# A change to a kernel

A Trainium2 kernel in Tile. Each change is traced through the code before it is run; then its result is given, and at the end why.

## The inputs

From the reference program:

~~~python
D_MODEL = 1024
BATCH = 1
SEQ = 512
DEPTH = 1
N_ATTN_HEADS = 8
HEAD_DIM = 64
ATTN_WIDTH = N_ATTN_HEADS * HEAD_DIM
CONV_GROUPS = 8
CONV_WIDTH = 512
CONV_K = 3
D_FF = 4 * D_MODEL
PLE_DIM = 256
Q_BLOCK = 128
EPS = 1e-6
SPLIT_SIZES = (ATTN_WIDTH, ATTN_WIDTH, ATTN_WIDTH, CONV_WIDTH, CONV_WIDTH, CONV_WIDTH, D_MODEL, D_MODEL)
SPLIT_POINTS = tuple(int(v) for v in np.cumsum(SPLIT_SIZES)[:-1])
D_IN = sum(SPLIT_SIZES)
kernel_name = 'hybrid_stickbreak_shortconv_block'
_drawn_inputs = setup_inputs
def setup_inputs(seed: int = 0) -> dict:
    key = jax.random.key(seed)
    ks = jax.random.split(key, 20)
    f32 = jnp.float32
    def nrm(k, shape, fan_in):
        return jax.random.normal(k, shape, f32) * (fan_in ** -0.5)
    def gain(k, shape):
        return jnp.ones(shape, f32) + 0.05 * jax.random.normal(k, shape, f32)
    return {
        'x': jax.random.normal(ks[0], (BATCH, SEQ, D_MODEL), f32),
        'p': jax.random.normal(ks[1], (DEPTH, BATCH, SEQ, PLE_DIM), f32),
        'g_pre_mix': gain(ks[2], (DEPTH, D_MODEL)),
        'w_in': nrm(ks[3], (DEPTH, D_MODEL, D_IN), D_MODEL),
        'b_gate': 0.1 * jax.random.normal(ks[4], (DEPTH, 2 * D_MODEL), f32),
        'w_conv': nrm(ks[5], (DEPTH, CONV_K, CONV_WIDTH), CONV_K),
        'w_attn_out': nrm(ks[6], (DEPTH, ATTN_WIDTH, D_MODEL), ATTN_WIDTH),
        'w_conv_out': nrm(ks[7], (DEPTH, CONV_WIDTH, D_MODEL), CONV_WIDTH),
        'w_o': nrm(ks[8], (DEPTH, D_MODEL, D_MODEL), D_MODEL),
        'g_post_mix': gain(ks[9], (DEPTH, D_MODEL)),
        'g_pre_mlp': gain(ks[10], (DEPTH, D_MODEL)),
        'w_up': nrm(ks[11], (DEPTH, D_MODEL, D_FF), D_MODEL),
        'w_down': nrm(ks[12], (DEPTH, D_FF, D_MODEL), D_FF),
        'g_post_mlp': gain(ks[13], (DEPTH, D_MODEL)),
        'g_ple': gain(ks[14], (DEPTH, D_MODEL)),
        'w_ple_gate': nrm(ks[15], (DEPTH, D_MODEL, D_MODEL), D_MODEL),
        'w_ple_proj': nrm(ks[16], (DEPTH, PLE_DIM, D_MODEL), PLE_DIM),
    }
def setup_inputs(seed=0):
    import zlib
    import numpy as np
    out = dict(_drawn_inputs(seed))
    spreads = {}
    factors = {'g_ple': 23.681}
    for name, (base, spread) in spreads.items():
        noise = np.random.default_rng([zlib.crc32(name.encode()), seed]).standard_normal(out[name].shape)
        drawn = base * np.exp(spread * noise) if base else spread * noise
        out[name] = __import__('jax').numpy.asarray(drawn.astype(out[name].dtype))
    for name, factor in factors.items():
        out[name] = (out[name] * factor).astype(out[name].dtype)
    return out
~~~

## The kernel

This version passes the check below.

~~~python
from contextlib import ExitStack
import concourse.bass as bass
import concourse.tile as tile
from concourse import mybir
from concourse.masks import make_identity
from concourse._compat import with_exitstack
F32 = mybir.dt.float32
F32R = mybir.dt.float32r
BF16 = mybir.dt.bfloat16
AF = mybir.ActivationFunctionType
ALU = mybir.AluOpType
PE = mybir.EngineType.PE
SP = mybir.EngineType.SP
P = 128
S = 512
D = 1024
NT = S // P
NK = D // P
H = 8
DH = 64
FF = 4096
NJ = FF // P // 2
EPS = 1e-6
CUTS = [[slice(0, 512), slice(512, 1024)]] * 3 + [[slice(0, 512), slice(512, 768), slice(768, 1024)]]
BLK = {3: (0, 512), 2: (512, 384), 0: (896, 128), 1: (1024, 256)}
WBLK = {0: (0, 512), 1: (512, 384), 3: (896, 128), 2: (1024, 256)}
@with_exitstack
def hybrid_block(ctx, tc, x, p, g_pre_mix, w_in, b_gate, w_conv, w_attn_out, w_conv_out, w_o,
                 g_post_mix, g_pre_mlp, w_up, w_down, g_post_mlp, g_ple, w_ple_gate, w_ple_proj, out):
    nc = tc.nc
    ctx.enter_context(tc.manual_schedule(engines={PE, SP}))
    x = x[0]
    out = out[0]
    p = p[0]
    w_in, w_conv, w_attn_out, w_conv_out = w_in[0], w_conv[0], w_attn_out[0], w_conv_out[0]
    w_o, w_up, w_down, w_pg, w_pp = w_o[0], w_up[0], w_down[0], w_ple_gate[0], w_ple_proj[0]
    big = ctx.enter_context(tc.tile_pool(name="big", bufs=16))
    wts = ctx.enter_context(tc.tile_pool(name="wts", bufs=13))
    raws = ctx.enter_context(tc.tile_pool(name="raws", bufs=4))
    tmp = ctx.enter_context(tc.tile_pool(name="tmp", bufs=5))
    gbp = ctx.enter_context(tc.tile_pool(name="gbp", bufs=2))
    one = ctx.enter_context(tc.tile_pool(name="one", bufs=1))
    sml = ctx.enter_context(tc.tile_pool(name="sml", bufs=8))
    psp = ctx.enter_context(tc.tile_pool(name="psp", bufs=8, space=bass.MemoryType.PSUM))
    sums = ctx.enter_context(tc.tile_pool(name="sums", bufs=1, space=bass.MemoryType.DRAM))
    def bigt(shape, dt=F32R, name="big"):
        return big.tile(shape, dt, tag="big", name=name)
    def bank():
        return psp.tile([P, 512], F32, tag="ps", name="ps")
    def tm(dt=F32):
        return tmp.tile([P, 512], dt, tag="tmp", name="tmp")
    def split(hi, lo, src):
        nc.scalar.copy(hi, src)
        nc.vector.tensor_tensor(lo, src, hi.bitcast(F32), op=ALU.subtract)
    def weights(loads, shape):
        raw = raws.tile(shape, F32, tag="raw", name="raw")
        for sel, src in loads(raw):
            nc.sync.dma_start(sel, src)
        lo = wts.tile(shape, F32R, tag="w", name="wlo")
        hi = wts.tile(shape, F32R, tag="w", name="whi")
        half = shape[1] // 2
        for sl in (slice(0, half), slice(half, 2 * half)):
            split(hi[:, sl], lo[:, sl], raw[:, sl])
        return hi, lo
    def w4(dt=F32):
        return wts.tile([P, 2, 512], dt, tag="w", name="w4")
    def wcols(w, c0):
        src = w[:, c0:c0 + P].rearrange("(k p) m -> p k m", p=P)
        return weights(lambda t: [(t, src)], [P, NK, P])
    def wrow(w, k):
        return weights(lambda t: [(t, w[k * P:(k + 1) * P, :])], [P, D])
    def mm3(ps, lh, ll, rh, rl, start, stop, onto=False):
        nc.tensor.matmul(ps, lh, rh, start=start, stop=False, skip_group_check=onto)
        nc.tensor.matmul(ps, lh, rl, start=False, stop=False, skip_group_check=onto)
        nc.tensor.matmul(ps, ll, rh, start=False, stop=stop, skip_group_check=onto)
    def proj(w, xs, nk=NK, k0=0):
        ps = bank()
        for k in range(nk):
            xh, xl = xs(k)
            mm3(ps, w[0][:, k0 + k], w[1][:, k0 + k], xh, xl, k == 0, k == nk - 1)
        return ps
    ident = one.tile([P, P], F32, name="ident")
    make_identity(nc, ident)
    mhalf = one.tile([P, 1], F32, name="mhalf")
    nc.gpsimd.memset(mhalf, -0.5)
    junk = one.tile([P, D], BF16, name="junk")
    cols = one.tile([P, 28], F32, name="cols")
    gcol = one.tile([P, NK], F32, name="gcol")
    def gain(g):
        t = gbp.tile([P, D], F32, tag="gb", name="gb")
        nc.sync.dma_start(t, g.broadcast_to([P, D]))
        return t
    def rstd_of(parts):
        ss = []
        for a in parts:
            s = sml.tile([P, 1], F32, tag="ss", name="ss")
            nc.scalar.activation(junk[:, 0:a.shape[-1]], a, AF.Square, scale=1.0 / 32.0, accum_out=s)
            ss.append(s)
        m = sml.tile([P, 1], F32, tag="ms", name="ms")
        if len(ss) == 1:
            nc.vector.tensor_scalar(m, ss[0], EPS, None, op0=ALU.add)
        else:
            nc.vector.scalar_tensor_tensor(m, ss[0], EPS, ss[1], op0=ALU.add, op1=ALU.add)
        r = sml.tile([P, 1], F32, tag="rs", name="rs")
        nc.gpsimd.tensor_tensor(r, m, mhalf, op=ALU.pow)
        return r
    def transposed2(dst, hn, t):
        tok = slice(t * P, (t + 1) * P)
        for g in range(2):
            ps = bank()
            for i in range(4):
                nc.tensor.transpose(ps[:, i * P:(i + 1) * P], hn[g][:, i * P:(i + 1) * P], ident)
            split(dst[0][g][:, :, tok], dst[1][g][:, :, tok], ps.rearrange("p (a b) -> p a b", b=P))
    def hpair(name):
        return ([bigt([P, 4, S], name=name + "h") for _ in range(2)],
                [bigt([P, 4, S], name=name + "l") for _ in range(2)])
    def mov(hp):
        return lambda k: (hp[0][k // 4][:, k % 4, :], hp[1][k // 4][:, k % 4, :])
    xin = [bigt([P, 2, D], F32, "xin") for _ in range(2)]
    vr = [bigt([P, 4, 512], F32, "vr") for _ in range(2)]
    vw = ([bigt([P, 4, 512], name="vh") for _ in range(2)], [bigt([P, 4, 512], name="vl") for _ in range(2)])
    def load_x(t):
        nc.sync.dma_start(xin[t // 2][:, t % 2, :], x[t * P:(t + 1) * P, :])
    def load_v(i):
        nc.sync.dma_start(vr[i // 2][:, 2 * (i % 2):2 * (i % 2) + 2, :],
                          w_in[i * 256:(i + 1) * 256, 1024:1536].rearrange("(k p) m -> p k m", p=P))
    def split_v(i):
        split(vw[0][i // 4][:, i % 4], vw[1][i // 4][:, i % 4], vr[i // 4][:, i % 4])
    load_x(0)
    grow = one.tile([8, P], F32, name="grow")
    nc.sync.dma_start(grow, g_pre_mix.rearrange("o (a b) -> (o a) b", b=P))
    load_x(1)
    for i in range(4):
        load_v(i)
    load_x(2)
    load_x(3)
    crow = one.tile([28, P], F32, name="crow")
    nc.sync.dma_start(crow[0:16, :], b_gate.rearrange("o (a b) -> (o a) b", b=P))
    nc.sync.dma_start(crow[16:28, :], w_conv.rearrange("o (a b) -> (o a) b", b=P))
    nc.scalar.activation(cols[:, 0:1], mhalf, AF.Sigmoid)
    warm = bank()
    def warmup(n):
        for _ in range(n):
            nc.tensor.transpose(warm[:, 0:P], ident, ident)
    h1 = hpair("h1")
    v2 = [bigt([P, 2, H, P], name="v2") for _ in range(2)]
    def head_scale(t, r):
        xt = xin[t // 2][:, t % 2, :]
        for hf in range(2):
            cs = slice(hf * 512, (hf + 1) * 512)
            done = nc.vector.tensor_scalar(xt[:, cs], xt[:, cs], r, None, op0=ALU.mult)
        return done
    def head_turn(t):
        xt = xin[t // 2][:, t % 2, :]
        ps = []
        for g in range(2):
            ps.append(bank())
            for i in range(4):
                k = 4 * g + i
                nc.tensor.transpose(ps[g][:, i * P:(i + 1) * P], xt[:, k * P:(k + 1) * P], ident)
        return ps
    def head_split(t, ps, ks):
        tok = slice(t * P, (t + 1) * P)
        for k in ks:
            g, i = k // 4, k % 4
            hi, lo = h1[0][g][:, i, tok], h1[1][g][:, i, tok]
            pk = ps[g][:, i * P:(i + 1) * P]
            nc.scalar.activation(hi, pk, AF.Copy, scale=gcol[:, k:k + 1])
            nc.vector.scalar_tensor_tensor(lo, pk, gcol[:, k:k + 1], hi.bitcast(F32), op0=ALU.mult, op1=ALU.subtract)
    def v_mm(t, ps, k):
        tok = slice(t * P, (t + 1) * P)
        mm3(ps, h1[0][k // 4][:, k % 4, tok], h1[1][k // 4][:, k % 4, tok],
            vw[0][k // 4][:, k % 4, :], vw[1][k // 4][:, k % 4, :], k == 0, k == NK - 1)
    def v_out(t, ps):
        split(v2[t // 2][:, t % 2, :, 0:DH], v2[t // 2][:, t % 2, :, DH:P], ps.rearrange("p (h d) -> p h d", d=DH))
    warmup(14)
    pc = bank()
    nc.tensor.transpose(pc[:, 0:8], grow, ident[0:8, 0:8])
    warmup(8)
    xs = [xin[t // 2][:, t % 2, :] for t in range(NT)]
    rs = {0: rstd_of([xs[0]])}
    nc.scalar.copy(gcol, pc[:, 0:8])
    scaled = head_scale(0, rs[0])
    with tc.issue_after(scaled.ins):
        rs[1] = rstd_of([xs[1]])
    ps0 = head_turn(0)
    head_split(0, ps0, range(0, 4))
    split_v(0)
    head_scale(1, rs[1])
    vps = [bank(), bank()]
    v_mm(0, vps[0], 0)
    ps1 = head_turn(1)
    split_v(1)
    head_split(1, ps1, range(0, 2))
    head_split(0, ps0, range(4, 6))
    head_split(1, ps1, range(2, 4))
    v_mm(0, vps[0], 1)
    for k in range(2):
        v_mm(1, vps[1], k)
    for k in range(2, NK):
        split_v(k)
        if k == 2:
            head_split(1, ps1, range(4, 6))
        if k == 3:
            for t in range(2):
                head_split(t, [ps0, ps1][t], range(6, 8))
        if k == 4:
            rs[2] = rstd_of([xs[2]])
            head_scale(2, rs[2])
        if k == 6:
            ps2 = head_turn(2)
        if k == 7:
            head_split(2, ps2, range(8))
            rs[3] = rstd_of([xs[3]])
            head_scale(3, rs[3])
        for t in range(2):
            v_mm(t, vps[t], k)
    for t in range(2):
        v_out(t, vps[t])
    for t in range(2, NT):
        ps = bank()
        for k in range(NK):
            if t == 2 and k == 4:
                head_split(3, head_turn(3), range(8))
            v_mm(t, ps, k)
        v_out(t, ps)
    pc = bank()
    nc.tensor.transpose(pc[:, 0:28], crow, ident[0:28, 0:28])
    nc.scalar.copy(cols, pc[:, 0:28])
    hx = mov(h1)
    wd = w_down.rearrange("(h j p) n -> j h p n", h=2, p=P)
    wsum = [sums.tile([P, 4, 2, 512], F32, name=f"wsum{i}") for i in range(NJ // 2)]
    unsaved = []
    def save_sums():
        while unsaved:
            dst, src = unsaved.pop(0)
            nc.sync.dma_start(dst, src)
    made = iter(range(NJ))
    def make_sums():
        save_sums()
        j = next(made)
        q = []
        for h in range(2):
            t = w4()
            nc.sync.dma_start(t, wd[j][h].rearrange("p (c n) -> p c n", c=2))
            q += [t[:, 0], t[:, 1]]
        dst = wsum[j // 2][:, :, j % 2, :]
        o = [w4(), w4()]
        t1, t2, t3, t4 = (o[i // 2][:, i % 2] for i in range(4))
        for r, x_, y_ in ((t1, q[1], q[0]), (t2, q[3], t1), (t3, q[3], q[1]), (t4, q[2], t2)):
            nc.gpsimd.tensor_tensor(r, x_, y_, op=ALU.subtract)
        unsaved.extend([(dst[:, 0:2], o[0]), (dst[:, 2:4], o[1])])
    def proj_q(j):
        a, b = st = [bigt([P, 3, S], name="st") for _ in range(2)]
        ps = proj(wcols(w_in, j * P), hx)
        nc.scalar.copy(a[0:64, 0], ps[0:64])
        nc.vector.tensor_tensor(a[64:128, 0], ps[0:64], a[0:64, 0].bitcast(F32), op=ALU.subtract)
        nc.scalar.copy(b[64:128, 0], ps[64:128])
        nc.vector.tensor_tensor(b[0:64, 0], ps[64:128], b[64:128, 0].bitcast(F32), op=ALU.subtract)
        return st
    def proj_k(j, st):
        ps = proj(wcols(w_in, 512 + j * P), hx)
        for s_, r, o in ((st[0], slice(0, 64), slice(64, 128)), (st[1], slice(64, 128), slice(0, 64))):
            for d in (r, o):
                nc.scalar.copy(s_[d, 1], ps[r])
                nc.vector.tensor_tensor(s_[d, 2], ps[r], s_[r, 1].bitcast(F32), op=ALU.subtract)
    def scores(st):
        beta = bigt([P, 1280], F32, "beta")
        keep = bigt([P, 1280], F32, "keep")
        for group in ((3,), (2, 0), (1,)):
            ps = bank()
            base = BLK[group[0]][0]
            for qb in group:
                c0, n = BLK[qb]
                c0 -= base
                lhs = st[:, 0, qb * P:(qb + 1) * P]
                nc.tensor.matmul(ps[:, c0:c0 + n], lhs, st[:, 1, 0:n], start=True, stop=False)
                nc.tensor.matmul(ps[:, c0:c0 + n], lhs, st[:, 2, 0:n], start=False, stop=True)
            n = sum(BLK[qb][1] for qb in group)
            nc.scalar.activation(beta[:, base:base + n], ps[:, 0:n], AF.Sigmoid, scale=0.125)
            nc.scalar.activation(keep[:, base:base + n], ps[:, 0:n], AF.Sigmoid, scale=-0.125)
        for qb in (3, 2, 0, 1):
            c0, n = BLK[qb]
            dg = slice(c0 + n - P, c0 + n)
            for t_, fill in ((beta, 0.0), (keep, 1.0)):
                nc.gpsimd.affine_select(t_[:, dg], t_[:, dg], pattern=[[-1, P]], compare_op=ALU.is_gt,
                                        fill=fill, base=0, channel_multiplier=1)
            kr = keep[:, c0:c0 + n][:, ::-1]
            nc.vector.tensor_tensor_scan(kr, kr, kr, 1.0, op0=ALU.mult, op1=ALU.bypass)
            nc.vector.tensor_tensor(beta[:, c0:c0 + n - 1], beta[:, c0:c0 + n - 1], keep[:, c0 + 1:c0 + n],
                                    op=ALU.mult)
        return beta
    def wtrans(w):
        wh = bigt([P, 1280], name="wth")
        wl = bigt([P, 1280], name="wtl")
        for group in ((0,), (1, 3), (2,)):
            ps = bank()
            base = WBLK[group[0]][0]
            n = 0
            for kb in group:
                c0 = WBLK[kb][0] - base
                for qb in range(kb, NT):
                    o = BLK[qb][0] + kb * P
                    nc.tensor.transpose(ps[:, c0 + (qb - kb) * P:c0 + (qb - kb + 1) * P], w[:, o:o + P], ident)
                n += WBLK[kb][1]
            split(wh[:, base:base + n], wl[:, base:base + n], ps[:, 0:n])
        return wh, wl
    oy_h = [bigt([P, 4, S], name="oyh") for _ in range(2)]
    oy_l = [bigt([P, 4, S], name="oyl") for _ in range(2)]
    def av(h, wt, of):
        ps = bank()
        for kb in range(NT):
            c0, n = WBLK[kb]
            lhs = v2[kb // 2][:, kb % 2, h, :]
            for i in range(2):
                nc.tensor.matmul(ps[:, kb * P:S], lhs, wt[i][:, c0:c0 + n], start=(kb == 0 and i == 0),
                                 stop=(kb == NT - 1 and i == 1))
        r, o = (slice(0, 64), slice(64, 128)) if h % 2 == 0 else (slice(64, 128), slice(0, 64))
        sh = tm()
        nc.scalar.copy(sh[r], ps[o])
        nc.vector.tensor_tensor(of[r], ps[r], sh[r], op=ALU.add)
        if h % 2 == 1:
            split(oy_h[0][:, h // 2], oy_l[0][:, h // 2], of)
    def conv_c(c):
        ps = proj(wcols(w_in, 2048 + c * P), hx)
        ct = tm()
        nc.scalar.copy(ct, ps)
        return ct
    def conv_u(c, ct):
        ps = proj(wcols(w_in, 2560 + c * P), hx)
        nc.vector.tensor_tensor(ct, ct, ps, op=ALU.mult)
        y = tm()
        wc = [cols[:, 16 + i * 4 + c:17 + i * 4 + c] for i in range(3)]
        nc.vector.tensor_scalar(y, ct, wc[2], None, op0=ALU.mult)
        for i, d in ((1, 1), (0, 2)):
            nc.vector.scalar_tensor_tensor(y[:, d:S], ct[:, 0:S - d], wc[i], y[:, d:S], op0=ALU.mult, op1=ALU.add)
        return y
    def conv_b(c, y):
        ps = proj(wcols(w_in, 1536 + c * P), hx)
        nc.vector.tensor_tensor(y, ps, y, op=ALU.mult)
        split(oy_h[1][:, c], oy_l[1][:, c], y)
    def gate(j, which):
        ps = proj(wcols(w_in, 3072 + 1024 * which + j * P), hx)
        sg = tm()
        nc.scalar.activation(sg, ps, AF.Sigmoid, bias=cols[:, 8 * which + j:8 * which + j + 1])
        return sg
    st = proj_q(0)
    proj_k(0, st)
    ct = conv_c(0)
    sg = [None, None]
    for j in range(4):
        wa = scores(st[0])
        wb = scores(st[1])
        y = conv_u(j, ct)
        conv_b(j, y)
        ta = wtrans(wa)
        if j < 3:
            st = proj_q(j + 1)
        else:
            sg[0] = gate(0, 0)
        tb = wtrans(wb)
        if j < 3:
            proj_k(j + 1, st)
        else:
            sg[1] = gate(0, 1)
        of = tm()
        av(2 * j, ta, of)
        av(2 * j + 1, tb, of)
        if j < 3:
            ct = conv_c(j + 1)
    m_h = [bigt([P, 4, S], name="mh") for _ in range(2)]
    m_l = [bigt([P, 4, S], name="ml") for _ in range(2)]
    xr = [bigt([P, 2, D], F32, "xr") for _ in range(2)]
    pf = bigt([P, NT, 256], F32, "pf")
    pt = bigt([P, 4, S], name="pt")
    wpl = bigt([P, 2, D], name="wpl")
    wph = bigt([P, 2, D], name="wph")
    wpr = bigt([P, 2, D], F32, "wpr")
    def oyc(part):
        return lambda k: (oy_h[part][:, k, :], oy_l[part][:, k, :])
    for j in range(NK):
        if j > 1:
            make_sums()
        sa, sc = sg if j == 0 else (next_gate if j == 1 else gate(j, 0), gate(j, 1))
        def two(t, j=j):
            return [(t[:, 4 * i:4 * i + 4], w[:, j * P:(j + 1) * P].rearrange("(k p) m -> p k m", p=P))
                    for i, w in ((1, w_conv_out), (0, w_attn_out))]
        wo2 = weights(two, [P, NK, P])
        save_sums()
        py = proj(wo2, oyc(1), 4, 4)
        nc.vector.tensor_tensor(sc, sc, py, op=ALU.mult)
        if j == 0:
            next_gate = gate(1, 0)
        py = proj(wo2, oyc(0), 4, 0)
        nc.vector.tensor_tensor(sa, sa, py, op=ALU.mult)
        nc.vector.tensor_tensor(sa, sa, sc, op=ALU.add)
        split(m_h[j // 4][:, j % 4], m_l[j // 4][:, j % 4], sa)
        if j == 3:
            for t in range(NT):
                nc.sync.dma_start(xr[t // 2][:, t % 2, :], x[t * P:(t + 1) * P, :])
        if j == 6:
            nc.sync.dma_start(pf, p[0].rearrange("(t p) d -> p t d", p=P))
            nc.sync.dma_start(wpr, w_pp.rearrange("(k p) m -> p k m", p=P))
            split(wph, wpl, wpr)
        if j == 7:
            for kk in range(2):
                ps = bank()
                for t in range(NT):
                    nc.tensor.transpose(ps[:, t * P:(t + 1) * P], pf[:, t, kk * P:(kk + 1) * P], ident)
                split(pt[:, kk], pt[:, 2 + kk], ps)
    def rows(nk, stat, w, tail, chain):
        acc = {}
        held = {}
        for k in range(nk):
            if nk == NK and k == 0:
                make_sums()
            if nk == NK and k == 3:
                save_sums()
            wk = wrow(w, k)
            if k >= nk - tail:
                held[k] = wk
                continue
            sh, sl = stat(k)
            for t in range(NT):
                tok = slice(t * P, (t + 1) * P)
                for hf in range(2):
                    if k == 0:
                        acc[t, hf] = bank()
                    cs = slice(hf * 512, (hf + 1) * 512)
                    mm3(acc[t, hf], sh[:, tok], sl[:, tok], wk[0][:, cs], wk[1][:, cs], k == 0, False)
        for t in range(NT):
            tok = slice(t * P, (t + 1) * P)
            for hf in range(2):
                cs = slice(hf * 512, (hf + 1) * 512)
                for k in range(nk - tail, nk):
                    sh, sl = stat(k)
                    wk = held[k]
                    mm3(acc[t, hf], sh[:, tok], sl[:, tok], wk[0][:, cs], wk[1][:, cs], False, k == nk - 1)
            chain(t, [acc[t, 0], acc[t, 1]])
    def residual1(xt, c, gpost, gnext):
        r = rstd_of([c])
        nc.vector.scalar_tensor_tensor(c, c, r, gpost, op0=ALU.mult, op1=ALU.mult)
        nc.vector.tensor_tensor(xt, xt, c, op=ALU.add)
        r2 = rstd_of([xt])
        nc.vector.scalar_tensor_tensor(c, xt, r2, gnext, op0=ALU.mult, op1=ALU.mult)
        return [c[:, 0:512], c[:, 512:1024]]
    def residual(xt, accs, gpost, gnext):
        r = rstd_of(accs)
        for hf in range(2):
            cs = slice(hf * 512, (hf + 1) * 512)
            y = tm()
            nc.vector.scalar_tensor_tensor(y, accs[hf], r, gpost[:, cs], op0=ALU.mult, op1=ALU.mult)
            nc.vector.tensor_tensor(xt[:, cs], xt[:, cs], y, op=ALU.add)
        r2 = rstd_of([xt])
        hn = []
        for hf in range(2):
            cs = slice(hf * 512, (hf + 1) * 512)
            y = tm()
            nc.vector.scalar_tensor_tensor(y, xt[:, cs], r2, gnext[:, cs], op0=ALU.mult, op1=ALU.mult)
            hn.append(y)
        return hn
    gpm = gain(g_post_mix)
    gml = gain(g_pre_mlp)
    hn1 = {}
    h2 = hpair("h2")
    def chain1(t, accs):
        hn1[t] = residual(xr[t // 2][:, t % 2, :], accs, gpm, gml)
        if t > 1:
            transposed2(h2, hn1[t - 2], t - 2)
    rows(NK, lambda k: (m_h[k // 4][:, k % 4], m_l[k // 4][:, k % 4]), w_o, 4, chain1)
    make_sums()
    pp = [bigt([P, 2, D], F32, "pp") for _ in range(2)]
    for t in range(NT):
        tok = slice(t * P, (t + 1) * P)
        for hf in range(2):
            cs = slice(hf * 512, (hf + 1) * 512)
            ps = bank()
            for kk in range(2):
                mm3(ps, pt[:, kk, tok], pt[:, 2 + kk, tok], wph[:, kk, cs], wpl[:, kk, cs], kk == 0, kk == 1)
            nc.scalar.copy(pp[t // 2][:, t % 2, cs], ps)
            if (t, hf) == (1, 0):
                transposed2(h2, hn1[2], 2)
    af = [bigt([P, 4, S], F32, "af") for _ in range(8)]
    def relu2(c, ps):
        r = tm()
        nc.scalar.activation(r, ps, AF.Relu)
        nc.vector.scalar_tensor_tensor(af[c // 4][:, c % 4], ps, 0.0, r, op0=ALU.max, op1=ALU.mult)
    hm = mov(h2)
    wu = []
    ups = []
    for half in range(2):
        ns = slice(half * 256, (half + 1) * 256)
        for c in range(2):
            if half == 0:
                wu.append(wcols(w_up, c * P))
                ups.append(bank())
            for k in range(NK):
                xh, xl = hm(k)
                mm3(ups[c][:, ns], wu[c][0][:, k], wu[c][1][:, k], xh[:, ns], xl[:, ns], k == 0, k == NK - 1)
            if half == 0 and c == 0:
                transposed2(h2, hn1[3], 3)
            if half == 1:
                relu2(c, ups[c])
    def quarter(m, n, g):
        return af[g + 4 * n][:, :, m * 256:(m + 1) * 256]
    for c in range(2, FF // P):
        if c == 8:
            gpl = gain(g_post_mlp)
            gle = gain(g_ple)
        if c % 3 == 0 and c < 27:
            make_sums()
        if c % 3 == 2:
            save_sums()
        relu2(c, proj(wcols(w_up, c * P), hm))
        if c > 16 and c % 4 == 3:
            g = c // 4 - 4
            nc.vector.tensor_tensor(quarter(1, 0, g), quarter(1, 0, g), quarter(1, 1, g), op=ALU.add)
    NI = NJ // 2
    ORDER = (1, 2, 6, 7, 5, 3, 4)
    LEFT = {1: (0, 0), 2: (0, 1), 6: (0, 0), 7: (0, 0), 5: (1, 0), 3: (0, 1), 4: (1, 1)}
    RIGHT = {1: (0, 0), 2: (1, 0), 3: (1, 1)}
    MADE = {5: 0, 6: 1, 7: 2, 4: 3}
    tiles, stat = {}, {}
    def load_t(n, i):
        raw = raws.tile([P, 2, 512], F32, tag="raw", name="raw")
        if n in RIGHT:
            r, c = RIGHT[n]
            r0 = r * FF // 2 + i * 2 * P
            src = w_down[r0:r0 + 2 * P, c * 512:(c + 1) * 512].rearrange("(k p) n -> p k n", p=P)
        else:
            src = wsum[i][:, MADE[n]]
        nc.sync.dma_start(raw, src)
        lo, hi = w4(F32R), w4(F32R)
        split(hi, lo, raw)
        for u in range(2):
            tiles[n, 2 * i + u] = hi[:, u], lo[:, u]
    def load_s(n, g):
        if (n, g) == (1, 0):
            hi, lo = (wts.tile([P, 4, 256], F32R, tag="w", name="s0") for _ in range(2))
        else:
            both = bigt([P, 2, 4, 256], name="sb")
            hi, lo = both[:, 0], both[:, 1]
        split(hi, lo, quarter(*LEFT[n], g))
        for v in range(4):
            stat[n, 4 * g + v] = hi[:, v], lo[:, v]
        a11, a12 = quarter(0, 0, g), quarter(0, 1, g)
        if n == 1:
            nc.vector.tensor_tensor(a11, quarter(1, 0, g), a11, op=ALU.subtract)
        elif n == 2:
            nc.vector.tensor_tensor(a12, a12, a11, op=ALU.subtract)
        elif n == 6:
            nc.vector.tensor_tensor(a11, quarter(1, 1, g), a11, op=ALU.subtract)
    xr2 = lambda t: xr[t // 2][:, t % 2, :]
    cx = {}
    hn2 = {}
    h3 = []
    acc = {}
    def chain2(t):
        hn2[t] = residual1(xr2(t), cx[t].rearrange("p a b -> p (a b)"), gpl, gle)
    def done(n, t):
        ps = acc[n, t]
        if n == 1:
            cx[t] = w4()
            cx[t + 2] = w4()
            nc.scalar.copy(cx[t][:, 0], ps)
        elif n == 2:
            nc.vector.tensor_tensor(cx[t][:, 0], ps, cx[t][:, 0], op=ALU.add)
        elif n == 6:
            nc.scalar.copy(cx[t + 2][:, 0], ps)
        elif n == 5:
            nc.scalar.copy(cx[t + 2][:, 1], ps)
            nc.scalar.copy(cx[t][:, 1], ps)
            nc.vector.tensor_tensor(cx[t + 2][:, 1], acc[7, t], cx[t + 2][:, 1], op=ALU.add)
        elif n == 3:
            nc.vector.tensor_tensor(cx[t][:, 1], ps, cx[t][:, 1], op=ALU.add)
        elif n == 4:
            nc.vector.tensor_tensor(cx[t + 2][:, 0], ps, cx[t + 2][:, 0], op=ALU.add)
    pgw = {}
    def load_pg(k):
        wl, wh = bigt([P, 2, D], name="pgl"), bigt([P, 2, D], name="pgh")
        for kk in range(2):
            pgw[k + kk] = (wh[:, kk], wl[:, kk])
            raw = raws.tile([P, D], F32, tag="raw", name="raw")
            nc.sync.dma_start(raw, w_pg[(k + kk) * P:(k + kk + 1) * P, :])
            split(wh[:, kk], wl[:, kk], raw)
    def turn(t):
        if not h3:
            h3.extend(hpair("h3"))
        transposed2(h3, hn2[t], t)
    plan_t = [(n, i) for n in ORDER for i in range(NI)]
    plan_s = [(n, g) for n in ORDER for g in range(4)]
    AFTER = {(3, 7): lambda: chain2(0), (4, 1): lambda: chain2(1), (4, 2): lambda: load_pg(0),
             (4, 4): lambda: load_pg(2), (4, 5): lambda: turn(0)}
    nt = ns = 0
    for n, i in plan_t:
        while ns < min(len(plan_s), plan_s.index((n, i // 2)) + 3):
            load_s(*plan_s[ns])
            ns += 1
        while nt < min(len(plan_t), plan_t.index((n, i)) + 4):
            load_t(*plan_t[nt])
            nt += 1
        for t in range(2):
            if i == 0:
                acc[n, t] = acc[{6: 1, 5: 6, 4: 7}[n], t] if n in (6, 5, 4) else bank()
            ts = slice(t * P, (t + 1) * P)
            for j in (2 * i, 2 * i + 1):
                sh, sl = stat[n, j]
                th, tl = tiles[n, j]
                mm3(acc[n, t], sh[:, ts], sl[:, ts], th, tl, j == 0 and n in (1, 2, 7, 3),
                    j == NJ - 1, n in (6, 5, 4))
            if i == NI - 1:
                done(n, t)
        if (n, i) in AFTER:
            AFTER[n, i]()
    turn(1)
    for t in range(2, NT):
        chain2(t)
        for k in range(2 * t, 2 * t + 2):
            pgw[k] = wrow(w_pg, k)
    def gated(t, cs, ps):
        n = cs.stop - cs.start
        sg = tm()[:, 0:n]
        nc.scalar.activation(sg, ps, AF.Sigmoid)
        nc.vector.tensor_tensor(sg, sg, pp[t // 2][:, t % 2, cs], op=ALU.mult)
        nc.vector.tensor_tensor(sg, sg, xr2(t)[:, cs], op=ALU.add)
        nc.sync.dma_start(out[t * P:(t + 1) * P, cs], sg)
    def pg_mm(ps, t, cs, k):
        tok = slice(t * P, (t + 1) * P)
        mm3(ps, h3[0][k // 4][:, k % 4, tok], h3[1][k // 4][:, k % 4, tok],
            pgw[k][0][:, cs], pgw[k][1][:, cs], k == 0, k == NK - 1)
    top = [(t, cs, bank()) for t in range(2) for cs in CUTS[0]]
    for half in range(2):
        for t in range(2):
            for k in range(4 * half, 4 * half + 4):
                for t_, cs, ps in top[2 * t:2 * t + 2]:
                    pg_mm(ps, t, cs, k)
            if (half, t) == (1, 1):
                turn(2)
            if (half, t) == (1, 0):
                for args in top[:2]:
                    gated(*args)
    turn(3)
    for args in top[2:]:
        gated(*args)
    for t in range(2, NT):
        for cs in CUTS[t]:
            ps = bank()[:, 0:cs.stop - cs.start]
            for k in range(NK):
                pg_mm(ps, t, cs, k)
            gated(t, cs, ps)
_INS = ['x', 'p', 'g_pre_mix', 'w_in', 'b_gate', 'w_conv', 'w_attn_out', 'w_conv_out', 'w_o', 'g_post_mix',
        'g_pre_mlp', 'w_up', 'w_down', 'g_post_mlp', 'g_ple', 'w_ple_gate', 'w_ple_proj']
_OUTS = [((1, 512, 1024), 'float32')]
def kernel(**inputs):
    import numpy as _np
    import concourse.bacc as _bacc
    import concourse.tile as _tile
    from concourse import mybir as _mybir
    from concourse.bass_utils import run_bass_kernel_spmd as _run
    nc = _bacc.Bacc("TRN2", target_bir_lowering=False, num_devices=1, dynamic_dma_scratch_size=1024)
    arrays, args = {}, []
    for name in _INS:
        a = _np.ascontiguousarray(inputs[name])
        arrays[f"in_{name}_dram"] = a
        args.append(nc.dram_tensor(f"in_{name}_dram", a.shape, _mybir.dt.from_np(a.dtype), kind="ExternalInput").ap())
    for i, (shape, dtype) in enumerate(_OUTS):
        dt = _mybir.dt.from_np(_np.dtype(dtype))
        args.append(nc.dram_tensor(f"out_{i}_dram", shape, dt, kind="ExternalOutput").ap())
    with _tile.TileContext(nc) as tc:
        hybrid_block(tc, *args)
    r = _run(nc, [arrays], core_ids=[0])
    got = tuple(r.results[0][f"out_{i}_dram"] for i in range(len(_OUTS)))
    return got[0]
~~~

## The check

Each version is built for the chip and then run in the instruction-level simulator with its race detector on. The run must end, and the outputs must be finite and agree with the reference within bounds. A version can fail by a data race, a semaphore race, a deadlock, NaN or inf, wrong values, a read of memory that it has not written, or a refusal by the build. The simulator fills memory that was never written with NaN and refuses most reads of bytes that still belong to an earlier tile. Tile gives a tile its slot at its first write; tiles of one tag take their slots in the order in which the code first writes them, while other ready work may be reordered; a deadlock over slots is found when the kernel is built. The race detector takes semaphore waits and drains, with what follows from them, as order. Queue order serves between TensorE's matmuls and transposes, except in the row-tile case below; on another engine it does not order a compute instruction's write after an earlier compute instruction's read, whatever the distance. It also counts as data races, when nothing orders them, two engines on one PSUM bank and 32-partition quadrant, reads included; two matmuls from different row tiles of one tiling mode into one bank and quadrant; and two Pool instructions in which different Q7 cores both read or both write the same 16 partitions, the cores being counted from each operand's start partition. A wait on an engine's compute instruction covers its earlier compute instructions. Most reads of SBUF or PSUM bytes last written under another tensor's name are refused, padding included.

## Change 1, to the kernel above

~~~diff
--- before.py
+++ after.py
@@ -20,6 +20,7 @@
 DH = 64
 FF = 4096
 NJ = FF // P // 2
+LATE = 150
 EPS = 1e-6
 CUTS = [[slice(0, 512), slice(512, 1024)]] * 3 + [[slice(0, 512), slice(512, 768), slice(768, 1024)]]
 BLK = {3: (0, 512), 2: (512, 384), 0: (896, 128), 1: (1024, 256)}
@@ -236,7 +237,8 @@
             dst, src = unsaved.pop(0)
             nc.sync.dma_start(dst, src)
     made = iter(range(NJ))
-    def make_sums():
+    def make_sums(eng=None):
+        eng = eng or nc.gpsimd
         save_sums()
         j = next(made)
         q = []
@@ -248,7 +250,7 @@
         o = [w4(), w4()]
         t1, t2, t3, t4 = (o[i // 2][:, i % 2] for i in range(4))
         for r, x_, y_ in ((t1, q[1], q[0]), (t2, q[3], t1), (t3, q[3], q[1]), (t4, q[2], t2)):
-            nc.gpsimd.tensor_tensor(r, x_, y_, op=ALU.subtract)
+            eng.tensor_tensor(r, x_, y_, op=ALU.subtract)
         unsaved.extend([(dst[:, 0:2], o[0]), (dst[:, 2:4], o[1])])
     def proj_q(j):
         a, b = st = [bigt([P, 3, S], name="st") for _ in range(2)]
@@ -344,7 +346,11 @@
         sg = tm()
         nc.scalar.activation(sg, ps, AF.Sigmoid, bias=cols[:, 8 * which + j:8 * which + j + 1])
         return sg
+    with tc.high_priority(-LATE):
+        make_sums(nc.vector)
     st = proj_q(0)
+    with tc.high_priority(-LATE):
+        make_sums(nc.vector)
     proj_k(0, st)
     ct = conv_c(0)
     sg = [None, None]
@@ -364,6 +370,8 @@
         else:
             sg[1] = gate(0, 1)
         of = tm()
+        with tc.high_priority(-LATE):
+            make_sums(nc.vector)
         av(2 * j, ta, of)
         av(2 * j + 1, tb, of)
         if j < 3:
@@ -463,58 +471,147 @@
     gml = gain(g_pre_mlp)
     hn1 = {}
     h2 = hpair("h2")
+    hf = [bigt([P, 2, 4, 256], F32, "hf") for _ in range(2)]
+    x1s = [sums.tile([P, 2, D], F32, name=f"x1s{i}") for i in range(2)]
+    pps = [sums.tile([P, 2, D], F32, name=f"pps{i}") for i in range(2)]
+    def turn2(t):
+        tok = slice(t * P, (t + 1) * P)
+        for g in range(2):
+            ps = bank()
+            for i in range(4):
+                nc.tensor.transpose(ps[:, i * P:(i + 1) * P], hn1[t][g][:, i * P:(i + 1) * P], ident)
+            p3 = ps.rearrange("p (a b) -> p a b", b=P)
+            split(h2[0][g][:, :, tok], h2[1][g][:, :, tok], p3)
+            nc.scalar.copy(hf[t // 2][:, g, :, (t % 2) * P:(t % 2 + 1) * P], p3)
     def chain1(t, accs):
         hn1[t] = residual(xr[t // 2][:, t % 2, :], accs, gpm, gml)
+        if t % 2 == 1:
+            nc.scalar.dma_start(x1s[t // 2], xr[t // 2])
         if t > 1:
-            transposed2(h2, hn1[t - 2], t - 2)
+            turn2(t - 2)
     rows(NK, lambda k: (m_h[k // 4][:, k % 4], m_l[k // 4][:, k % 4]), w_o, 4, chain1)
     make_sums()
     pp = [bigt([P, 2, D], F32, "pp") for _ in range(2)]
     for t in range(NT):
         tok = slice(t * P, (t + 1) * P)
-        for hf in range(2):
-            cs = slice(hf * 512, (hf + 1) * 512)
+        for h_ in range(2):
+            cs = slice(h_ * 512, (h_ + 1) * 512)
             ps = bank()
             for kk in range(2):
                 mm3(ps, pt[:, kk, tok], pt[:, 2 + kk, tok], wph[:, kk, cs], wpl[:, kk, cs], kk == 0, kk == 1)
             nc.scalar.copy(pp[t // 2][:, t % 2, cs], ps)
-            if (t, hf) == (1, 0):
-                transposed2(h2, hn1[2], 2)
+            if (t, h_) == (1, 0):
+                turn2(2)
+        if t % 2 == 1:
+            nc.scalar.dma_start(pps[t // 2], pp[t // 2])
     af = [bigt([P, 4, S], F32, "af") for _ in range(8)]
     def relu2(c, ps):
         r = tm()
         nc.scalar.activation(r, ps, AF.Relu)
         nc.vector.scalar_tensor_tensor(af[c // 4][:, c % 4], ps, 0.0, r, op0=ALU.max, op1=ALU.mult)
     hm = mov(h2)
-    wu = []
-    ups = []
+    FIRST = 2
+    wu, ups = {}, {}
     for half in range(2):
         ns = slice(half * 256, (half + 1) * 256)
-        for c in range(2):
+        for c in (0, NJ):
             if half == 0:
-                wu.append(wcols(w_up, c * P))
-                ups.append(bank())
+                wu[c] = wcols(w_up, c * P)
+                ups[c] = bank()
             for k in range(NK):
                 xh, xl = hm(k)
                 mm3(ups[c][:, ns], wu[c][0][:, k], wu[c][1][:, k], xh[:, ns], xl[:, ns], k == 0, k == NK - 1)
             if half == 0 and c == 0:
-                transposed2(h2, hn1[3], 3)
+                turn2(3)
             if half == 1:
                 relu2(c, ups[c])
+    f11, f21, f12, f22 = hf[0][:, 0], hf[0][:, 1], hf[1][:, 0], hf[1][:, 1]
+    nc.vector.tensor_tensor(f11, f12, f11, op=ALU.subtract)
+    nc.vector.tensor_tensor(f12, f22, f12, op=ALU.subtract)
+    nc.vector.tensor_tensor(f22, f22, f11, op=ALU.subtract)
+    nc.vector.tensor_tensor(f21, f21, f22, op=ALU.subtract)
+    rt = {}
+    for n, f in ((6, f22), (7, f12), (4, f21)):
+        both = bigt([P, 2, 4, 256], name="tb")
+        rt[n] = both[:, 0], both[:, 1]
+        split(*rt[n], f)
+    for n, r, c in ((1, 0, 0), (2, 1, 0), (3, 1, 1), (5, 0, 1)):
+        cs = slice(c * 256, (c + 1) * 256)
+        rt[n] = h2[0][r][:, :, cs], h2[1][r][:, :, cs]
     def quarter(m, n, g):
         return af[g + 4 * n][:, :, m * 256:(m + 1) * 256]
-    for c in range(2, FF // P):
-        if c == 8:
-            gpl = gain(g_post_mlp)
-            gle = gain(g_ple)
-        if c % 3 == 0 and c < 27:
-            make_sums()
-        if c % 3 == 2:
-            save_sums()
-        relu2(c, proj(wcols(w_up, c * P), hm))
-        if c > 16 and c % 4 == 3:
-            g = c // 4 - 4
-            nc.vector.tensor_tensor(quarter(1, 0, g), quarter(1, 0, g), quarter(1, 1, g), op=ALU.add)
+    up_s, up_ps, ct = {}, {}, {}
+    def up_load(c):
+        r = []
+        for h in range(2):
+            raw = raws.tile([P, NK, P], F32, tag="raw", name="raw")
+            nc.sync.dma_start(raw, w_up[:, (c + h * NJ) * P:(c + h * NJ + 1) * P].rearrange("(k p) m -> p k m", p=P))
+            r.append(raw)
+        a11, a12, a21, a22 = r[0][:, 0:4], r[0][:, 4:8], r[1][:, 0:4], r[1][:, 4:8]
+        def both(lo_n, hi_n, src):
+            lo, hi = (wts.tile([P, NK, P], F32R, tag="w", name="us") for _ in range(2))
+            split(hi, lo, src)
+            up_s[c, lo_n] = hi[:, 0:4], lo[:, 0:4]
+            up_s[c, hi_n] = hi[:, 4:8], lo[:, 4:8]
+        both(1, 2, r[0])
+        s1 = tm().rearrange("p (k m) -> p k m", m=P)
+        nc.vector.tensor_tensor(s1, a21, a22, op=ALU.add)
+        nc.vector.tensor_tensor(a21, a11, a21, op=ALU.subtract)
+        nc.vector.tensor_tensor(a11, s1, a11, op=ALU.subtract)
+        nc.vector.tensor_tensor(a12, a12, a11, op=ALU.subtract)
+        both(6, 3, r[0])
+        both(7, 4, r[1])
+        one_ = wts.tile([P, 2, 4, P], F32R, tag="w", name="us1")
+        split(one_[:, 0], one_[:, 1], s1)
+        up_s[c, 5] = one_[:, 0], one_[:, 1]
+    def up_mm(c, n):
+        onto = n in (6, 5, 3, 4)
+        key = {6: 1, 5: 1, 3: 1, 4: 7}.get(n, n)
+        if not onto:
+            up_ps[c, n] = bank()
+        ps = up_ps[c, key][:, 0:256]
+        sh, sl = up_s[c, n]
+        th, tl = rt[n]
+        for k in range(4):
+            mm3(ps, sh[:, k], sl[:, k], th[:, k], tl[:, k], k == 0 and not onto, k == 3, onto)
+        if n == 1:
+            ct[c] = w4()
+            nc.scalar.copy(ct[c][:, 0, 0:256], ps)
+        c11, c12, c21, c22 = (ct[c][:, i // 2, 256 * (i % 2):256 * (i % 2) + 256] for i in range(4))
+        if n == 2:
+            nc.vector.tensor_tensor(c11, ps, c11, op=ALU.add)
+        elif n == 6:
+            nc.scalar.copy(c21, ps)
+        elif n == 7:
+            nc.scalar.copy(c22, ps)
+        elif n == 5:
+            nc.vector.tensor_tensor(c22, ps, c22, op=ALU.add)
+        elif n == 4:
+            nc.vector.tensor_tensor(c21, ps, c21, op=ALU.add)
+        elif n == 3:
+            nc.scalar.copy(c12, ps)
+            nc.scalar.activation(ct[c], ct[c], AF.Relu)
+            for h in range(2):
+                nc.scalar.activation(af[c // 4 + 4 * h][:, c % 4], ct[c][:, h], AF.Square)
+            if c % 4 == 3:
+                g = c // 4
+                nc.vector.tensor_tensor(quarter(1, 0, g), quarter(1, 0, g), quarter(1, 1, g), op=ALU.add)
+    for c in range(1, FIRST):
+        for h in range(2):
+            relu2(c + h * NJ, proj(wcols(w_up, (c + h * NJ) * P), hm))
+    split(*rt[5], f11)
+    order = sorted((7 * c + 2 * i, c, n) for c in range(FIRST, NJ) for i, n in enumerate((1, 2, 6, 7, 5, 4, 3)))
+    up_load(FIRST)
+    for _, c, n in order:
+        if n == 1 and c + 1 < NJ:
+            up_load(c + 1)
+            if c in (4, 8):
+                make_sums(nc.vector)
+            if c in (6, 10):
+                save_sums()
+        up_mm(c, n)
+    gpl = gain(g_post_mlp)
+    gle = gain(g_ple)
     NI = NJ // 2
     ORDER = (1, 2, 6, 7, 5, 3, 4)
     LEFT = {1: (0, 0), 2: (0, 1), 6: (0, 0), 7: (0, 0), 5: (1, 0), 3: (0, 1), 4: (1, 1)}
@@ -550,7 +647,12 @@
             nc.vector.tensor_tensor(a12, a12, a11, op=ALU.subtract)
         elif n == 6:
             nc.vector.tensor_tensor(a11, quarter(1, 1, g), a11, op=ALU.subtract)
-    xr2 = lambda t: xr[t // 2][:, t % 2, :]
+    back = {}
+    xr2 = lambda t: back['x', t // 2][:, t % 2, :]
+    def reload(name, src):
+        for i in range(2):
+            back[name, i] = bigt([P, 2, D], F32, name)
+            nc.sync.dma_start(back[name, i], src[i])
     cx = {}
     hn2 = {}
     h3 = []
@@ -589,7 +691,7 @@
         transposed2(h3, hn2[t], t)
     plan_t = [(n, i) for n in ORDER for i in range(NI)]
     plan_s = [(n, g) for n in ORDER for g in range(4)]
-    AFTER = {(3, 7): lambda: chain2(0), (4, 1): lambda: chain2(1), (4, 2): lambda: load_pg(0),
+    AFTER = {(7, 0): lambda: reload('x', x1s), (4, 6): lambda: reload('p', pps), (3, 7): lambda: chain2(0), (4, 1): lambda: chain2(1), (4, 2): lambda: load_pg(0),
              (4, 4): lambda: load_pg(2), (4, 5): lambda: turn(0)}
     nt = ns = 0
     for n, i in plan_t:
@@ -621,7 +723,7 @@
         n = cs.stop - cs.start
         sg = tm()[:, 0:n]
         nc.scalar.activation(sg, ps, AF.Sigmoid)
-        nc.vector.tensor_tensor(sg, sg, pp[t // 2][:, t % 2, cs], op=ALU.mult)
+        nc.vector.tensor_tensor(sg, sg, back['p', t // 2][:, t % 2, cs], op=ALU.mult)
         nc.vector.tensor_tensor(sg, sg, xr2(t)[:, cs], op=ALU.add)
         nc.sync.dma_start(out[t * P:(t + 1) * P, cs], sg)
     def pg_mm(ps, t, cs, k):
~~~

### Trace

1. Hunks in order.
 - `LATE = 150`: a constant.
 - `make_sums(eng=None)`: the four subtractions may go to VectorE. It touches tag "w" and `wsum`.
 - Six early `make_sums(nc.vector)` calls inside `tc.high_priority(-LATE)`: two around `proj_q(0)`, one per trip of the head loop. They touch tag "w" and SP DMAs.
 - After `h2`: new `hf` (2 tiles, tag "big"), DRAM `x1s` and `pps`, `turn2` in place of `transposed2`, and ACT-queue stores of `xr` and `pp`.
 - The up projection becomes a seven-product scheme: `tb` (3 tiles, "big"), `up_load` (7 tiles of tag "w" per c, 2 raws, 1 tmp), `up_mm` (3 banks per c, `ct[c]` from tag "w"). The `save_sums` calls at `c % 3 == 2` go.
 - `xr2` reads `back['x']`, `gated` reads `back['p']`; `AFTER` gains two reloads.

2. `make_sums` count. Early calls 2 + 4 = 6; `j > 1` in the NK loop gives 6, so 12; `rows(NK)` at k = 0 gives 13; the call after `rows` 14; c in (4, 8) gives 16. `made = iter(range(NJ))` has 16 entries, so `next` never runs dry and every `wsum` half is produced. The last pair is saved at c = 10. VectorE takes fp32 SBUF operands that all start at partition 0, so the instruction is legal. Closed.

3. "big" slots (16). At `turn2(0)`: `m_h`, `m_l` 4, `xr` 2, `pt`, `wph`, `wpl` 3, which is 9; `h2` 4 and `hf[0]` make 14. `pp[0]` and `hf[1]` make 16, even before the `m` tiles go. Later `h2` 4, `tb` 3 and `af` 8 make 15. In the last trips `back['x']` 2, pg 4, `h3` 4, `back['p']` 2 and four `sb` make 16, with `af` gone after `load_s(4, 3)`. Does any of this stall? The totals fit.

4. Do `xr` and `pp` get saved whole? `nc.scalar.dma_start(x1s[t // 2], xr[t // 2])` runs at odd t, after both halves are final, and `pps` likewise. The reloads read tiles of the same names, and Tile tracks those dependencies. Closed.

5. Is the arithmetic right? After the four subtractions, f11 = B12-B11 (T1), f12 = B22-B12 (T3), f22 = B22-T1 (T2), f21 = B21-T2. Stationary: s1 = A21+A22, a21 = A11-A21, a11 = s1-A11, a12 = A12-a11. Then 1+2 gives C11, 1+6+7+4 gives C21, 1+6+7+5 gives C22 and 1+6+5+3 gives C12. `key` sends 6, 5, 3 to bank 1 and 4 to bank 7. At n = 5 bank 1 holds P1+P6+P5, and c22 held P7, so the sum is C22. At n = 4 c21 held P1+P6 and bank 7 holds P7 plus P4, so C21 is right. `split(*rt[5], f11)` overwrites the B12 columns of `h2` only after the c = 1 projections read them. The values close.

6. Tag "w", 13 slots of 4 KiB. The first writes of `up_load(c)` are 2 + 2 + 2 tiles of [P, 8, 128] and one [P, 2, 4, 128], so 7. `ct[c] = w4()` is an eighth, first written by `nc.scalar.copy(ct[c][:, 0, 0:256], ps)` at n = 1. In the code `up_load(c + 1)` stands before `up_mm(c, 1)`, so `ct[c]` takes its slot after all seven tiles of c + 1.

7. PE order. `order` sorts on 7c + 2i with n = 1, 2, 6, 7, 5, 4, 3. For c = 2 and 3 it runs: 2n1 (14), 2n2 (16), 2n6 (18), 2n7 (20), 3n1 (21), 2n5 (22), 3n2 (23), 2n4 (24), 3n6 (25), 2n3 (26), 3n7 (27). PE is in `tc.manual_schedule(engines={PE, SP})`, so this order is kept.

8. First trip. Slots wanted up to `ct[2]`: 7 + 7 + 1 = 15. Do 2n1 and 2n2 free enough? They release the (1, 2) pair of c = 2, which leaves 13. The pair `o` of the 14th `make_sums` looks like an extra load of 2, since its `save_sums` now comes only at c = 4. With it held, c = 3 gets 4 free slots plus the 2 released: its pairs (1,2), (6,3), (7,4). Those six writes let go of both raws of c = 3, so SP can pass the raw loads of c = 4 and c = 5 (4 raw slots) and issue the saves. That returns 2 slots: one for the last tile of c = 3 and one for `ct[2]`. So 2n6 can run, and this suspicion does not bite. Live then: c = 2 has 5, c = 3 has 7, `ct[2]` 1: 13, all full.

9. Second trip. `up_load(4)` wants 7 slots and `ct[3]` comes eighth behind them. What is released before 3n6?
 - 2n5 ends the only tile of product 5: 1.
 - 3n2 ends the (1, 2) pair of c = 3: 2.
 - 2n4 ends the (7, 4) pair of c = 2: 2.
 That makes 5. The (6, 3) pair of c = 2 and `ct[2]` wait for 2n3, which stands after 3n6 on PE.

10. Must 3n6 wait for `ct[3]`? `key` maps 6 to 1, so 3n6 accumulates into `up_ps[3, 1]`, the bank that the scalar copy into `ct[3]` reads as P1. The write after that read must wait for the copy. The copy needs the slot of `ct[3]`, eighth in line with 5 free. The remaining three would come from 2n3's pair and `ct[2]`, and 2n3 stands behind 3n6. The circle is: 3n6 → copy to `ct[3]` → last two tiles of c = 4 → 2n3 → 3n6.

11. Can another release break it? The other holders are the (6, 3), (7, 4) pairs and single tile of c = 3, whose last uses 3n3, 3n4 and 3n5 also follow 3n6. No pair `o` is left after step 8. `ct[2]` is still written at 2n3 by `nc.scalar.copy(c12, ps)` and read by the Relu, so it cannot go early. Nothing else in tag "w" is live.

12. Remaining places. Banks per c are 1, 2 and 7, so two overlapping c need 6 of 8. tmp gets one `s1` per c, released by its split. `gpl` and `gle` load after `gpm` and `gml` are done. None of these fails earlier.

13. Weighing. Arithmetic, "big" slots, DRAM round trips and sum counts close. The shortage in tag "w" does not depend on timing: slot order follows the code, PE order is fixed, and three slots are missing at 3n6. The forecast is a cycle over slots, which the build finds when it allocates them.

Verdict before the run: it deadlocks (chance of passing: 5 in 100).

### Result

The version deadlocked.

~~~text
DeadlockException: Deadlock detected!
Tile us_3721 (needed by I-3724, InstTensorTensor from kernel.py::55) is waiting for a slot of tag 'w' of pool 'wts' (bufs=13); all of that tag's slots are held by us1_3645, us_3613, us_3614, us_3637, us_3638, us_3641, us_3642, us_3708, us_3709, us_3717, us_3718, us_3722, w4_3661.
If the tiles on a line above must be live at the same time, raise bufs= for their tag or give some of them another tag.
  line 771, in kernel: with _tile.TileContext(nc) as tc:
~~~

## Trying a fix

Steps 9 and 10 found it: `us_3721` and two later tiles lack slots while `us_3613`, `us_3614` and `w4_3661` wait for 2n3, behind 3n6. Calling `up_mm(c, 1)` before `up_load(c + 1)` puts `ct[c]` ahead of that queue, with every tag "w" size kept.

~~~diff
--- before.py
+++ after.py
@@ -604,4 +604,5 @@
     up_load(FIRST)
     for _, c, n in order:
+        up_mm(c, n)
         if n == 1 and c + 1 < NJ:
             up_load(c + 1)
@@ -610,5 +611,4 @@
             if c in (6, 10):
                 save_sums()
-        up_mm(c, n)
     gpl = gain(g_post_mlp)
     gle = gain(g_ple)
~~~

`ct[3]` gets a slot by 3n2, so 3n6 and 2n3 can run. After 3n7 six tiles remain, and the seven of c = 4 make 13; `ct[4]` follows 3n5. With a held pair `o`, c = 6 first gets five tiles, and 5n5 and 6n2 free the rest plus `ct[6]`. The margin is zero but the order closes. The later slots of tag "big" and the numerical bounds remain the risks. Chance of passing: 77 in 100.

The patched version passed the check.

The run confirms that putting `ct[c]` ahead of the tiles of c + 1 closes the cycle, and that no second fault was hidden behind it; the patched version was not run on a chip. The patch cures the fault and keeps the seven products. It gives up some overlap: the tiles of c + 1 now queue behind the copy into `ct[c]`, so their splits cannot run before product 1 of c ends. `make_sums` and `save_sums` stay inside the condition, which now stands after `up_mm(c, n)`.

## Why change 1 failed

The deciding rule, from the check, is that tiles of one tag are first written in code order, while `tc.manual_schedule(engines={PE, SP})` fixes the order on PE. Before the change the up projection took only weight pairs from tag "w": `relu2` put its result into `af` through `tmp`, so no result of the projection stood in line behind the next weights.

On a chip. The build stops while the instructions are being ordered, so no program exists and nothing reaches a chip.

The trace in hindsight. Step 10 decided it, resting on the PE order in step 7 and the release count in step 9; all three hold. The message also settles the doubt of step 8: among the holders only one is a `w4` tile, which fits `ct[2]`, so the pair `o` had been released. The patched version changes only the place of `ct[c]` in that line, and it passed.

To carry over. When a change prefetches the next trip's tiles into the tag that also holds this trip's result, count the slots in order of first write at each instruction of a manually ordered engine. Check whether the result's copy must precede a matmul that stands before the releases it needs.
